# A change to a kernel

A Trainium2 kernel in raw Bass. Each change is traced through the code before it is run; then its result is given, and at the end why.

## The inputs

From the reference program:

~~~python
D_MODEL = 1024
BATCH = 1
SEQ = 512
DEPTH = 2
DEC_BATCH = 8
DEC_SEQ = 4
PAST_LEN = 2048
PAGE_SIZE = 128
HEAD_DIM = 64
NSA_W = D_MODEL // 2
GM_W = D_MODEL // 4
POOL_W = D_MODEL // 4
MIX_W = NSA_W + GM_W + POOL_W
N_HEADS = NSA_W // HEAD_DIM
N_KV_HEADS = 2
GROUP = N_HEADS // N_KV_HEADS
CMP_STRIDE = 16
CMP_LEN = 2 * CMP_STRIDE
CMP_HID = HEAD_DIM
SLC_BLOCK = 64
SLC_TOPK = 16
WINDOW = 512
WIN_QB = 128
SLC_QC = 32
FORCE_SCORE = 1.0e4
ROPE_THETA = 10000.0
SCALE = HEAD_DIM ** -0.5
GM_HEADS = GM_W // HEAD_DIM
GM_CHUNK = 128
POOL_GROUPS = 4
POOL_GW = POOL_W // POOL_GROUPS
POOL_WINDOWS = (2, 4, 8, 16)
POOL_HIST = max(POOL_WINDOWS) - 1
D_FF = 256 * ((8 * D_MODEL // 3 + 255) // 256)
ALPHA = (2 * DEPTH) ** 0.25
BETA = (8 * DEPTH) ** -0.25
LN_EPS = 1e-5
Q_W = N_HEADS * HEAD_DIM
KV_W = 2 * N_KV_HEADS * HEAD_DIM
GATE_W = 3 * N_HEADS
N_IN = SPLITS[-1] + POOL_W
kernel_name = 'nsa_gmlp_pool_hybrid_step'
~~~

The reference program's inputs, by name, type and shape:

~~~text
x_prompt: float32 [1, 512, 1024]
x_sample: float32 [8, 4, 1024]
cache_kv_cmp: float32 [2, 160, 128, 2, 2, 64]
cache_kv_slc: float32 [2, 160, 128, 2, 2, 64]
state_kv_win: float32 [2, 8, 512, 2, 2, 64]
state_pool: float32 [2, 8, 15, 256]
page_table: int32 [8, 16]
ln_g: float32 [2, 3, 1024]
ln_b: float32 [2, 3, 1024]
ffn_w_in: float32 [2, 2, 1024, 5632]
ffn_w_out: float32 [2, 2, 2816, 1024]
w_in: float32 [2, 1024, 2072]
w_o: float32 [2, 1024, 1024]
cmp_pe: float32 [2, 2, 32, 64]
cmp_w1: float32 [2, 2, 32, 64, 64]
cmp_w2: float32 [2, 2, 64, 64]
gm_ln_g: float32 [2, 256]
gm_ln_b: float32 [2, 256]
gm_ws: float32 [2, 4, 128, 128]
gm_b: float32 [2, 4, 128]
pool_w: float32 [2, 4, 64, 64]
pool_scale: float32 [2, 256]
~~~

## The kernel

This version passes the check below. Parts that the changes do not touch are left out, as marked.

~~~python
import numpy as np
import concourse.bass as bass
from concourse import mybir
from contextlib import ExitStack
F32 = mybir.dt.float32
BF16 = mybir.dt.bfloat16
I32 = mybir.dt.int32
ACT = mybir.ActivationFunctionType
ALU = mybir.AluOpType
X = mybir.AxisListType.X
ds = bass.ds
P = 128
DEPTH, D, DFF = 2, 1024, 2816
TP, B, TS = 512, 8, 4
NS = B * TS
T = TP + NS
TH = T // 2
KD, KF = D // P, DFF // P
PAST, PAGE, NPG = 2048, 128, 16
HD, SCALE = 64, 64 ** -0.5
ALPHA = (2 * DEPTH) ** 0.25
EPS, NEG = 1e-5, -1e30
CW, NCH = 352, 6
PJW = CW * NCH
# ... lines 25 to 30 stand in the diff
NC_S, NC_P = PAST // 16 - 1, TP // 16 - 1
NTOP = 13
WINS = (2, 4, 8, 16)
NWI, NWO, NCR = 50, 22, 18
CR_DMAS = 4 * NPG + 1 + 2 * 2 * NPG + 2 * 2 * NPG
# ... lines 36 to 50 left out
def at(l, per_layer, n):
    return l * per_layer + n
def build(nc, x_in, wi, wo, cmp_t, slc_k, slc_v, win_k, win_v, win_rows, hist_rows, table, par, consts, tri,
          o_x, o_cmp_p, o_cmp_s, o_slc_p, o_slc_s, o_win_p, o_win_s, o_pool_p, o_pool_s, o_gv):
    ctx = ExitStack()
    sb = lambda n, s, d=F32: ctx.enter_context(nc.sbuf_tensor(n, s, d))
    sem = lambda n: ctx.enter_context(nc.semaphore(n))
    with ctx:
        x = sb("x", [P, KD, T])
        R = sb("R", [P, KD * T])
        WI = sb("WI", [P, 2, 16, P])
        WO = sb("WO", [P, 2, KF * P])
        H = sb("H", [P, KF * T])
        CR = sb("CR", [P, 2, 4096])
        qT = sb("qT", [P, 4, TP])
        kT = sb("kT", [P, 2, TP])
        knew = sb("knew", [P, 2, NS])
        Qblk = sb("Qblk", [P, B, 2, TS, 4])
        kcT = sb("kcT", [P, B, NC_S])
        vc = sb("vc", [P, B, P])
        hidb = sb("hidb", [HD, 4, 2, P])
        OT = sb("OT", [P, 3, 4, NS])
        Z = sb("Z", [P, 3264])
        C = sb("C", [P, NCONST])
        PR = sb("PR", [P, NPAR])
        TRI = sb("TRI", [P, 2, P], BF16)
        peb = sb("peb", [HD, 2])
        sm = sb("sm", [P, 192])
        pt_sb = sb("pt_sb", [1, B * NPG], I32)
        PS = ctx.enter_context(nc.psum_tensor("PS", [P, 8, 512], F32))
        cat = R[:, :].rearrange("p (k t) -> p k t", k=KD)
        h = H[:, :].rearrange("p (k t) -> p k t", k=KF)
        pj = H[:, 0:5 * PJW].rearrange("p (t c) -> p t c", t=5)
# ... lines 84 to 88 left out
        mu, rs = Z[:, 2 * T:3 * T], Z[:, 3 * T:4 * T]
        ysum, qsum = Z[:, 4 * T:5 * T], Z[:, 5 * T:6 * T]
# ... lines 91 to 103 stand in the diff
        def cst(n, rows=P):
            a, w = CONST[n]
            return C[0:rows, a:a + w]
# ... lines 107 to 109 left out
        ident = cst("ident")
        ones = cst("ones")
# ... lines 112 to 115 left out
        expand = WI[0:32, 1, :, :]
# ... lines 117 to 119 left out
        wi_full = [sem("wi_full0"), sem("wi_full1")]
        wo_full = [sem("wo_full0"), sem("wo_full1")]
        cr_full = [sem("cr_full0"), sem("cr_full1")]
        wi_done, wo_done, cr_freed = sem("wi_done"), sem("wo_done"), sem("cr_freed")
# ... lines 124 to 134 left out
        w2_ready, kc_ready = sem("w2_ready"), sem("kc_ready")
        sm_pe, sm_dve, sm_act, sm_toact = sem("sm_pe"), sem("sm_dve"), sem("sm_act"), sem("sm_toact")
        sk_ready, sk_freed = sem("sk_ready"), sem("sk_freed")
        cp_pe, cp_dve, cp_act, cp_toact = sem("cp_pe"), sem("cp_dve"), sem("cp_act"), sem("cp_toact")
        sc_ready, nm_ready, p_ready, pt_ready = sem("sc_ready"), sem("nm_ready"), sem("p_ready"), sem("pt_ready")
        ptc_ready, pv_done, o_freed = sem("ptc_ready"), sem("pv_done"), sem("o_freed")
# ... lines 141 to 250 left out
        def _(pe):
            def mm(out, lhsT, rhs, start, stop):
                return nc.tensor.matmul(out, lhsT, rhs, start=start, stop=stop, skip_group_check=True)
# ... lines 254 to 361 left out
            def compress_beside(l):
                def beside(i, p, after):
                    base = at(l, 18, 0) + 4 * i
                    if not after:
                        pe.wait_ge(cr_full[p], 16 * (at(l, CR_DMAS, NPG) + NPG * i))
# ... lines 367 to 372 left out
                    if not after:
                        pe.drain().then_inc(cr_freed, 1)
                return beside
            def compress_prompt(l):
                base = at(l, 18, 16)
                pe.wait_ge(tr_freed, at(l, 10, 10 + 2))
# ... lines 379 to 492 stand in the diff
                        last = mm(PS[:, 4 * kv + t, g * NC_P:(g + 1) * NC_P],
                                  qT[kv * HD:kv * HD + HD, g, t * P:(t + 1) * P],
                                  kcTp[kv * HD:kv * HD + HD, :], g == 0, True)
                last.then_inc(cp_pe, 1)
                for t in range(NT):
                    pe.wait_ge(cp_dve, at(l, 9, 1 + 2 * t))
                    for hh in range(8):
                        o = 512 + t * 248 + (hh % 2 * 4 + hh // 2) * NC_P
                        last = nc.tensor.transpose(PS[0:NC_P, 4 + hh // 4, hh % 4 * P:(hh % 4 + 1) * P],
                                                   R[:, o:o + NC_P], ident)
                    last.then_inc(cp_pe, 1)
                    pe.wait_ge(cp_dve, at(l, 9, 2 + 2 * t))
                    for hh in range(8):
                        kv = hh % 2
# ... lines 507 to 542 stand in the diff
                for u in range(64 + 2):
                    if u < 64:
                        scores(u)
                    if 1 <= u <= 64:
# ... lines 547 to 552 stand in the diff
                    r = ROWS[t]
                    w = (prm("ws") if t < NT else prm("wss", NS)).rearrange("p (h t) -> p h t", h=4)
# ... lines 555 to 559 left out
            def pooling(l):
# ... lines 561 to 564 left out
                for g in range(4):
                    c0 = C_P + g * HD
# ... lines 567 to 600 left out
            def mixer_out(l):
# ... lines 602 to 604 left out
                with pe.Fori(0, 2) as i:
                    for p in range(2):
# ... lines 607 to 614 left out
                        pe.drain().then_inc(wi_done, 1)
            pe.sem_inc(wi_done, 2)
            pe.sem_inc(w2_ready, 2)
            pe.sem_inc(wo_done, 2)
            pe.sem_inc(cr_freed, 2)
# ... lines 620 to 623 left out
            with pe.Fori(0, DEPTH) as l:
# ... lines 625 to 627 left out
                ln_stats(l, 0)
# ... lines 629 to 638 stand in the diff
                mixer_out(l)
# ... lines 640 to 644 left out
        def _(act):
            def af(out, in_, func, **kw):
                return nc.scalar.activation(out, in_, func, **kw)
            def ffn_in(l, f):
                with act.Fori(0, KF // 2) as i:
                    for p in range(2):
                        act.wait_ge(wi_done, at(l, NWI, (KF + 6) * f + p + 3) + 2 * i)
                        act.wait_ge(gu_freed, at(l, 44, 22 * f + p + 1) + 2 * i)
                        af(sil[:, p, :, :], PS[:, 4 * p:4 * p + 2, 0:TH], ACT.Silu).then_inc(sil_ready, 1)
# ... lines 654 to 669 left out
            def project(l):
# ... lines 671 to 677 left out
                act.drain()
# ... lines 679 to 683 left out
            def gelu(base, v, n):
                act.wait_ge(hp_ready, base + v + 1)
                act.wait_ge(w2_ready, base + v + 1)
                af(hidb[:, 2 + v % 2, :, 0:n], hidb[:, 0, :, 0:n], ACT.Gelu_apprx_tanh,
                   bias=peb[:, v % 2:v % 2 + 1]).then_inc(hid_ready, 1)
            def compress_pe(l):
                act.wait_ge(pe_ready, at(l, 1, 1))
                af(peb[:, :], PS[0:HD, 7, 0:2], ACT.Copy)
                act.drain().then_inc(peb_ready, 1)
            def compress_beside(l):
                def beside(i, p):
# ... lines 695 to 713 stand in the diff
                    n = (u // 16 + 1) * P
# ... lines 715 to 722 stand in the diff
                    for a in range(2):
                        last = af(cat[g % 2 * HD:g % 2 * HD + HD, 6 + g // 2, a * TH:(a + 1) * TH],
                                  PS[0:HD, (7, 4)[a], 0:TH], ACT.Copy, scale=prm("ps", HD)[:, g:g + 1])
                    last.then_inc(pl_done, 1)
            act.sem_inc(hid_ready, 1)
            act.sem_inc(x_ready, 1)
            with act.Fori(0, DEPTH) as l:
# ... lines 730 to 735 left out
                act.wait_ge(con_loaded, 32)
# ... lines 737 to 743 stand in the diff
                ln(l, 1)
# ... lines 745 to 748 left out
        def _(dve):
            V = nc.vector
            def settle():
                dve.drain()
            def tt(out, a, b, op):
                return V.tensor_tensor(out, a, b, op)
            def ffn_in(l, f):
                with dve.Fori(0, KF // 2) as i:
                    for p in range(2):
                        dve.wait_ge(sil_ready, at(l, 44, 22 * f + p + 1) + 2 * i)
                        V.scalar_tensor_tensor(h[:, ds(2 * i + p, 1), :].rearrange("p o (a t) -> p (o a) t", a=2),
                                               sil[:, p, :, :], 0.5, PS[:, 4 * p + 2:4 * p + 4, 0:TH],
                                               ALU.mult, ALU.mult).then_inc(gu_freed, 1)
# ... lines 762 to 889 left out
            def compressed(base, v, n, b):
# ... lines 891 to 899 left out
                last.then_inc(kc_ready, 1)
# ... lines 901 to 913 left out
            def take_out(br, scaled):
# ... lines 915 to 921 stand in the diff
                            last = tt(dst, src.rearrange("p b (t g) -> p b t g", g=4),
                                      rd.rearrange("p b (t g) -> p b t g", g=4), ALU.mult)
# ... lines 924 to 1045 stand in the diff
            def merge(r, t, src, tmp):
                out = pj[0:r, t, 0:512].rearrange("p (g h d) -> p g h d", g=4, h=2)
                t4 = tmp.rearrange("p (g h d) -> p g h d", g=4, h=2)
                for br in range(3):
                    tt(out if br == 0 else t4, src(br), gate(r, t, br), ALU.mult)
                    settle()
                    if br:
                        tt(out, out, t4, ALU.add)
                        settle()
            def prompt_compressed(l):
                dve.wait_ge(cp_pe, at(l, 9, 1))
                for t in range(NT):
                    for kv in range(2):
                        o = 512 + t * 248 + kv * 124
                        tt(R[:, o:o + 124].rearrange("p (h n) -> p h n", h=4),
                           PS[:, 4 * kv + t, 0:124].rearrange("p (h n) -> p h n", h=4),
                           cst("cadd")[:, t * 31:(t + 1) * 31].rearrange("p (o n) -> p o n", o=1)
                           .to_broadcast([P, 4, NC_P]), ALU.add)
                settle()
                sc = R[:, 512:512 + 992].rearrange("p (u n) -> p u n", u=32)
                m32 = Z[:, 0:32]
                mb = lambda: m32.rearrange("p (u o) -> p u o", o=1).to_broadcast([P, 32, NC_P])
                V.tensor_reduce(m32, sc, X, ALU.max)
                settle()
# ... lines 1070 to 1076 stand in the diff
                for t in range(NT):
                    s3 = R[:, 512 + t * 248:512 + (t + 1) * 248].rearrange("p (h n) -> p h n", h=8)
                    V.scalar_tensor_tensor(s3, cst("cadd")[:, t * 31:(t + 1) * 31].rearrange("p (o n) -> p o n", o=1)
                                           .to_broadcast([P, 8, NC_P]), -1.0, s3, ALU.is_ge, ALU.mult)
                settle()
                tt(sc, sc, mb(), ALU.mult).then_inc(cp_dve, 1)
                for t in range(NT):
                    dve.wait_ge(cp_pe, at(l, 9, 2 + 2 * t))
                    V.tensor_copy(R[0:NC_P, 1536:2560].rearrange("p (a n) -> p a n", a=2), PS[0:NC_P, 4:6, :])\
                        .then_inc(cp_dve, 1)
                    dve.wait_ge(cp_pe, at(l, 9, 3 + 2 * t))
# ... lines 1088 to 1121 stand in the diff
                    if 1 <= u <= 64:
# ... lines 1123 to 1128 stand in the diff
                    dve.wait_ge(gm_ready, at(l, 5, t + 1))
                    b = (prm("gmb") if t < NT else prm("gmbs", NS)).rearrange("p (h o) -> p h o", o=1)\
                        .to_broadcast([r, 4, HD])
                    tmp = Z[0:r, 1088:1344].rearrange("p (h d) -> p h d", h=4)
# ... lines 1133 to 1135 left out
                    tt(u, u, Z[0:r, 1088:1344], ALU.mult).then_inc(gm_done, 1)
                    settle()
            def pooling(l):
                for g in range(4):
# ... lines 1140 to 1144 left out
                    dve.drain().then_inc(pd_done, 1)
            def turn_rows(l):
                for k in range(6):
# ... lines 1148 to 1150 left out
                    dve.drain().then_inc(ct_done, 1)
            for s, n in ((gu_freed, 2), (y_added, 2), (pj_freed, 5), (tr_freed, 2), (cm_freed, 2), (kc_ready, 2),
                         (sk_freed, 2)):
                dve.sem_inc(s, n)
# ... lines 1155 to 1158 left out
            with dve.Fori(0, DEPTH) as l:
                ffn_in(l, 0)
                add_y(l, 0, compress_beside(l))
                ln(l, 0)
                rope(l)
# ... lines 1164 to 1172 stand in the diff
                add_y(l, 1)
                ln(l, 1)
# ... lines 1175 to 1202 left out
    c0, s0 = 16 * np.arange(P)[:, None], 64 * np.arange(32)[None]
# ... lines 1204 to 1214 left out
    put("idx", np.tile(np.arange(30), (P, 1)))
    put("eps", np.full((P, 1), EPS))
    return c
def kernel(**inputs):
# ... lines 1219 to 1223 left out
    L = DEPTH
# ... lines 1225 to 1293 left out
    kv = lambda n, b, s: o[n].reshape(L, b, s, 2, 2, HD)
# ... lines 1295 to 1297 left out
~~~

## The check

Each version is built for the chip and then run in the instruction-level simulator with its race detector on. The run must end, and the outputs must be finite and agree with the reference within bounds. A version can fail by a data race, a semaphore race, a deadlock, NaN or inf, wrong values, a read of memory that it has not written, or a refusal by the build. The simulator fills memory that was never written with NaN and refuses most reads of bytes that still belong to an earlier tile.

## Change 1, to the kernel above

~~~diff
--- before.py
+++ after.py
@@ -25,6 +25,7 @@
 C_KV, C_GT, C_U, C_V, C_P = 512, 1280, 1304, 1560, 1816
 NT = TP // P
 ROWS = [P] * NT + [NS]
+SAMPLE_AT = (0, 3, 6, 9, 14, 17, 20, 24, 27, 30, 33, 35, 37, 39, 42, 45, 48, 52, 55, 58, 62)
 NPHYS = B * NPG * 5 // 4
 LOT = 8
 NW = 4
@@ -91,13 +92,14 @@
         pbuf = Z[:, 0:1024].rearrange("p (a n) -> p a n", a=2)
         ptbuf = Z[:, 1024:2048].rearrange("p (a n) -> p a n", a=2)
         Madd = Z[:, 2048:3072].rearrange("p (c r) -> p c r", c=NPG)
-        colx, diag, rden = Z[:, 0:256], Z[:, 256:512], Z[:, 512:768]
-        snew = Z[0:NS, 768:1024]
-        selb = Z[:, 1024:1280]
-        stmp = Z[:, 1280:1792]
+        W0 = WI[:, 0, :, :].rearrange("p k n -> p (k n)")
+        colx, diag, rden = W0[:, 0:256], W0[:, 256:512], W0[:, 512:768]
+        snew = W0[0:NS, 768:1024]
+        mtmp = W0[:, 1024:1536]
         den, nmx = sm[:, 0:64], sm[:, 64:128]
         w8 = sm[:, 128:136]
         s2 = sm[:, 136:144]
+        s3 = sm[:, 190:192]
         gst = sm[:, 144:174].rearrange("p (t s) -> p t s", t=5)
         gmv = sm[:, 174:184].rearrange("p (t s) -> p t s", t=5)
         grs = sm[:, 184:189]
@@ -379,114 +381,118 @@
                 for v in range(2):
                     pe.wait_ge(cm_freed, base + v + 1)
                     hidden(v, True)
-                pe.drain().then_inc(wi_done, 1)
                 for v in range(2):
                     compressed(base, v, NC_P)
-            def sample_softmax_and_pv(l, s0, d0, state_pv, br):
-                pe.wait_ge(sm_dve, at(l, 18, d0))
-                for a in range(2):
-                    last = nc.tensor.transpose(PS[:, 0, a * P:(a + 1) * P], colx[:, a * P:(a + 1) * P], ident)
-                last.then_inc(sm_pe, 1)
-                pe.wait_ge(sm_dve, at(l, 18, d0 + 1))
-                mm(PS[:, 1, 0:256], ones, diag, True, True).then_inc(sm_pe, 1)
-                pe.wait_ge(sm_dve, at(l, 18, d0 + 2))
-                mm(PS[:, 0, 0:256], ones, colx, True, True).then_inc(sm_pe, 1)
-                mm(PS[:, 2, 0:256], pj[0:NS, NT, C_KV + 256 * (br + 1) + P:C_KV + 256 * (br + 1) + 2 * P], snew,
-                   True, False)
-                state_pv()
-            def sample_attention(l):
+            def cmp_scores(l):
                 pe.wait_ge(kc_ready, at(l, 18, 18 + 2))
                 for b in range(B):
-                    last = mm(PS[0:NC_S, 0, b * 32:(b + 1) * 32], kcT[:, b, :], Qblk[:, b, :, :, :], True, True)
+                    last = mm(PS[0:NC_S, 6, b * 32:(b + 1) * 32], kcT[:, b, :], Qblk[:, b, :, :, :], b == 0, True)
                 last.then_inc(sm_pe, 1)
+            def cmp_turn(l):
                 pe.wait_ge(sm_dve, at(l, 18, 1))
                 for a in range(2):
-                    last = nc.tensor.transpose(PS[:, 1, a * NC_S:(a + 1) * NC_S], R[0:NC_S, a * P:(a + 1) * P],
+                    last = nc.tensor.transpose(PS[:, 7, a * NC_S:(a + 1) * NC_S], R[0:NC_S, a * P:(a + 1) * P],
                                                ident[0:NC_S, 0:NC_S])
                 last.then_inc(sm_pe, 1)
+            def cmp_turn_back(l):
                 pe.wait_ge(sm_dve, at(l, 18, 2))
                 for a in range(2):
-                    last = nc.tensor.transpose(PS[0:NC_S, 0, a * P:(a + 1) * P],
+                    last = nc.tensor.transpose(PS[0:NC_S, 6, a * P:(a + 1) * P],
                                                R[:, 256 + a * NC_S:256 + (a + 1) * NC_S], ident)
                 last.then_inc(sm_pe, 1)
+            def cmp_output(l):
                 pe.wait_ge(sm_dve, at(l, 18, 3))
-                mm(PS[0:64, 1, 0:32], R[0:NC_S, 768:832], cst("selmap", NC_S), True, True)
+                mm(PS[0:64, 7, 0:32], R[0:NC_S, 768:832], cst("selmap", NC_S), True, True)
                 for b in range(B):
-                    last = mm(PS[:, 2, b * 32:(b + 1) * 32], vc[0:NC_S, b, :], R[0:NC_S, 512 + b * 32:544 + b * 32],
+                    last = mm(PS[:, 5, b * 32:(b + 1) * 32], vc[0:NC_S, b, :], R[0:NC_S, 512 + b * 32:544 + b * 32],
                               b == 0, True)
                 last.then_inc(sm_pe, 1)
+            def turn_selection(l):
                 pe.wait_ge(sm_dve, at(l, 18, 4))
                 own(pe)
-                nc.tensor.transpose(PS[0:32, 1, 0:64], R[0:64, 832:864], ident[0:64, 0:64]).then_inc(sm_pe, 1)
+                nc.tensor.transpose(PS[0:32, 7, 0:64], R[0:64, 832:864], ident[0:64, 0:64]).then_inc(sm_pe, 1)
+            def expand_selection(l):
                 pe.wait_ge(sm_dve, at(l, 18, 5))
                 pe.wait_ge(wi_full[1], 16 * at(l, NWI // 2, KF // 2 + 1))
                 for c in range(NPG):
-                    last = mm(PS[:, 3 + c // 8, c % 8 * 64:c % 8 * 64 + 64], expand[:, c, :], R[0:32, 864:928],
+                    last = mm(PS[:, 6 + c // 8, c % 8 * 64:c % 8 * 64 + 64], expand[:, c, :], R[0:32, 864:928],
                               c % 8 == 0, True)
                 last.then_inc(sm_pe, 1)
-                pe.drain().then_inc(wi_done, 1)
+            def win_scores(l):
+                pe.wait_ge(sm_dve, at(l, 18, 6))
                 pe.wait_ge(cr_full[0], 16 * at(l, CR_DMAS, 4 * NPG + 1))
                 for b in range(B):
                     for c in range(NW):
-                        last = mm(PS[:, 5 + b // 4, (b % 4 * NW + c) * 32:(b % 4 * NW + c + 1) * 32],
-                                  CR[:, 0, b * 512 + c * P:b * 512 + (c + 1) * P], Qblk[:, b, :, :, :],
-                                  b % 4 == 0 and c == 0, True)
-                last.then_inc(cr_freed, 1)
-                mm(PS[0:NS, 7, 0:256], knew[:, 1, :], Qblk[:, :, :, :, :], True, True).then_inc(sm_pe, 1)
-                def win_pv():
-                    pe.wait_ge(cr_full[1], 16 * at(l, CR_DMAS, 4 * NPG + 1))
-                    pw = R[:, 0:1024].rearrange("p (c r) -> p c r", c=NW)
-                    for b in range(B):
-                        for c in range(NW):
-                            last = mm(PS[:, 2, b * 32:(b + 1) * 32], CR[:, 1, (b * NW + c) * P:(b * NW + c + 1) * P],
-                                      pw[:, c, b * 32:(b + 1) * 32], False, b == B - 1 and c == NW - 1)
+                        mm(PS[:, 6 + b // 4, (b % 4 * NW + c) * 32:(b % 4 * NW + c + 1) * 32],
+                           CR[:, 0, b * 512 + c * P:b * 512 + (c + 1) * P], Qblk[:, b, :, :, :],
+                           b % 4 == 0 and c == 0, True)
+                mm(PS[0:NS, 5, 0:256], knew[:, 1, :], Qblk[:, :, :, :, :], True, True).then_inc(sm_pe, 1)
+                pe.drain().then_inc(cr_freed, 1)
+            def turn_maxima(l, d):
+                pe.wait_ge(sm_dve, at(l, 18, d))
+                for a in range(2):
+                    last = nc.tensor.transpose(PS[:, 6, a * P:(a + 1) * P], colx[:, a * P:(a + 1) * P], ident)
+                last.then_inc(sm_pe, 1)
+            def spread_maxima(l, d):
+                pe.wait_ge(sm_dve, at(l, 18, d))
+                mm(PS[:, 7, 0:256], ones, diag, True, True).then_inc(sm_pe, 1)
+            def denominators(l, d):
+                pe.wait_ge(sm_dve, at(l, 18, d))
+                mm(PS[:, 6, 0:256], ones, colx, True, True).then_inc(sm_pe, 1)
+            def new_values(l, br, stop):
+                c0 = C_KV + 256 * (br + 1) + P
+                return mm(PS[:, 5, 0:256], pj[0:NS, NT, c0:c0 + P], snew, True, stop)
+            def win_values(l):
+                new_values(l, 1, False)
+                pe.wait_ge(cr_full[1], 16 * at(l, CR_DMAS, 4 * NPG + 1))
+                pw = R[:, 0:1024].rearrange("p (c r) -> p c r", c=NW)
+                for b in range(B):
+                    for c in range(NW):
+                        last = mm(PS[:, 5, b * 32:(b + 1) * 32], CR[:, 1, (b * NW + c) * P:(b * NW + c + 1) * P],
+                                  pw[:, c, b * 32:(b + 1) * 32], False, b == B - 1 and c == NW - 1)
+                last.then_inc(sm_pe, 1)
+                pe.drain().then_inc(cr_freed, 1)
+            def slc_scores(l, j):
+                p = j % 2
+                if j == 0:
+                    pe.wait_ge(sm_dve, at(l, 18, 11))
+                pe.wait_ge(cr_full[p], 16 * at(l, CR_DMAS, 4 * NPG + 1 + 2 * NPG * (j // 2 + 1)))
+                for q in range(2):
+                    b = 2 * j + q
+                    pe.wait_ge(sk_freed, at(l, 8, b + 1))
+                    for c in range(NPG):
+                        last = mm(PS[:, 6 + q, c * 32:(c + 1) * 32], CR[:, p, (q * NPG + c) * P:(q * NPG + c + 1) * P],
+                                  Qblk[:, b, :, :, :], c == 0, True)
+                    last.then_inc(sk_ready, 1)
+                pe.drain().then_inc(cr_freed, 1)
+            def slc_new_scores(l):
+                mm(PS[0:NS, 5, 0:256], knew[:, 0, :], Qblk[:, :, :, :, :], True, True).then_inc(sm_pe, 1)
+            def slc_values(l, j):
+                p = j % 2
+                if j == 0:
+                    new_values(l, 0, False)
+                pe.wait_ge(cr_full[p], 16 * at(l, CR_DMAS, 8 * NPG + 1 + 2 * NPG * (j // 2 + 1)))
+                pv = R[:, 0:4096].rearrange("p (c r) -> p c r", c=NPG)
+                for q in range(2):
+                    r = slice((2 * j + q) * 32, (2 * j + q + 1) * 32)
+                    for c in range(NPG):
+                        last = mm(PS[:, 5, r], CR[:, p, (q * NPG + c) * P:(q * NPG + c + 1) * P],
+                                  pv[:, c, r], False, j == 3 and q == 1 and c == NPG - 1)
+                if j == 3:
                     last.then_inc(sm_pe, 1)
-                    pe.drain().then_inc(cr_freed, 1)
-                sample_softmax_and_pv(l, 8, 7, win_pv, 1)
-                with pe.Fori(0, 2) as i:
-                    for p in range(2):
-                        pe.wait_ge(cr_full[p], 16 * (at(l, CR_DMAS, 6 * NPG + 1) + 2 * NPG * i))
-                        for q in range(2):
-                            v = 2 * p + q
-                            pe.wait_ge(sk_freed, at(l, 8, v + 1) + 4 * i)
-                            for c in range(NPG):
-                                last = mm(PS[:, 5 + q, c * 32:(c + 1) * 32],
-                                          CR[:, p, (q * NPG + c) * P:(q * NPG + c + 1) * P],
-                                          Qblk[:, ds(4 * i + v, 1), :, :, :], c == 0, True)
-                            last.then_inc(sk_ready, 1)
-                        pe.drain().then_inc(cr_freed, 1)
-                mm(PS[0:NS, 7, 0:256], knew[:, 0, :], Qblk[:, :, :, :, :], True, True).then_inc(sm_pe, 1)
-                def slc_pv():
-                    ps = R[:, 0:4096].rearrange("p (c r) -> p c r", c=NPG)
-                    with pe.Fori(0, 2) as i:
-                        for p in range(2):
-                            pe.wait_ge(cr_full[p], 16 * (at(l, CR_DMAS, 10 * NPG + 1) + 2 * NPG * i))
-                            for q in range(2):
-                                for c in range(NPG):
-                                    r = ds((4 * i + 2 * p + q) * 32, 32)
-                                    last = mm(PS[:, 2, r], CR[:, p, (q * NPG + c) * P:(q * NPG + c + 1) * P],
-                                              ps[:, c, r], False, c == NPG - 1)
-                            last.then_inc(cr_freed, 1)
-                    mm(PS[:, 2, 0:256], pj[0:NS, NT, C_KV + 256 + P:C_KV + 256 + 2 * P], snew, False, True)\
-                        .then_inc(sm_pe, 1)
-                pe.wait_ge(sm_dve, at(l, 18, 11))
-                pe.wait_ge(sm_dve, at(l, 18, 12))
-                for a in range(2):
-                    last = nc.tensor.transpose(PS[:, 0, a * P:(a + 1) * P], colx[:, a * P:(a + 1) * P], ident)
-                last.then_inc(sm_pe, 1)
-                pe.wait_ge(sm_dve, at(l, 18, 13))
-                mm(PS[:, 1, 0:256], ones, diag, True, True).then_inc(sm_pe, 1)
-                pe.wait_ge(sm_dve, at(l, 18, 14))
-                mm(PS[:, 0, 0:256], ones, colx, True, True).then_inc(sm_pe, 1)
-                mm(PS[:, 2, 0:256], ident, R[:, 4096:4352], True, False)
-                slc_pv()
+                pe.drain().then_inc(cr_freed, 1)
+            def turn_outputs(l):
                 pe.wait_ge(sm_dve, at(l, 18, 15))
                 for br in range(3):
                     for g in range(4):
-                        last = nc.tensor.transpose(PS[0:NS, 3 + br, g * P:(g + 1) * P], OT[:, br, g, :], ident)
+                        last = nc.tensor.transpose(PS[0:NS, 5 + br, g * P:(g + 1) * P], OT[:, br, g, :], ident)
                 last.then_inc(sm_pe, 1)
+            def give_back(l):
+                pe.wait_ge(sm_dve, at(l, 18, 18))
+                pe.wait_ge(o_freed, at(l, 8, 8))
+                pe.drain().then_inc(wi_done, 2)
             def prompt_compressed(l):
-                pe.wait_ge(sm_dve, at(l, 18, 18))
+                pe.wait_ge(kc_ready, at(l, 18, 18 + 2))
                 for t in range(NT):
                     for hh in range(8):
                         g, kv = hh // 2, hh % 2
@@ -507,36 +513,36 @@
                         last = mm(PS[:, 6, hh * HD:(hh + 1) * HD], R[0:NC_P, 1536 + hh * P:1536 + (hh + 1) * P],
                                   vcp[0:NC_P, kv * HD:kv * HD + HD], hh == 0, True)
                     last.then_inc(cp_pe, 1)
-            def prompt_attention(l):
+            def prompt_attention(l, pieces):
                 def unit(u):
                     g8, hh = u // 8, u % 8
                     return g8 // 2, g8 % 2, hh % 2, hh // 2
                 def scores(u):
                     t, br, kv, g = unit(u)
                     n = (t + 1) * P
-                    if u >= 3:
-                        pe.wait_ge(p_ready, at(l, 64, u - 2))
+                    if u >= 2:
+                        pe.wait_ge(p_ready, at(l, 64, u - 1))
                     r = slice(kv * HD, kv * HD + HD)
-                    mm(PS[:, u % 3, 0:n], qT[r, g, t * P:(t + 1) * P], kT[r, br, 0:n], True, False)
-                    mm(PS[:, u % 3, n - P:n], TRI[:, 1, :], TRI[:, 0, :], False, True).then_inc(sc_ready, 1)
+                    mm(PS[:, u % 2, 0:n], qT[r, g, t * P:(t + 1) * P], kT[r, br, 0:n], True, False)
+                    mm(PS[:, u % 2, n - P:n], TRI[:, 1, :], TRI[:, 0, :], False, True).then_inc(sc_ready, 1)
                 def turn(u):
                     t, br, kv, g = unit(u)
                     pe.wait_ge(p_ready, at(l, 64, u + 1))
                     if u >= 2:
                         pe.wait_ge(ptc_ready, at(l, 64, u - 1))
                     for c in range(t + 1):
-                        last = nc.tensor.transpose(PS[:, 3 + u % 2, c * P:(c + 1) * P],
+                        last = nc.tensor.transpose(PS[:, 2 + u % 2, c * P:(c + 1) * P],
                                                    pbuf[:, u % 2, c * P:(c + 1) * P], ident)
                     last.then_inc(pt_ready, 1)
                 def times_v(u):
                     t, br, kv, g = unit(u)
                     g8, hh = u // 8, u % 8
                     pe.wait_ge(ptc_ready, at(l, 64, u + 1))
-                    if hh == 0 and g8 >= 2:
-                        pe.wait_ge(o_freed, at(l, 8, g8 - 1))
+                    if hh == 0 and g8 >= 1:
+                        pe.wait_ge(o_freed, at(l, 8, g8))
                     c0 = C_KV + 256 * (br + 1) + P + kv * HD
                     for c in range(t + 1):
-                        last = mm(PS[:, 5 + g8 % 2, hh * HD:(hh + 1) * HD], ptbuf[:, u % 2, c * P:(c + 1) * P],
+                        last = mm(PS[:, 4, hh * HD:(hh + 1) * HD], ptbuf[:, u % 2, c * P:(c + 1) * P],
                                   pj[:, c, c0:c0 + HD], hh == 0 and c == 0, c == t)
                     last.then_inc(pv_done, 1)
                 pe.wait_ge(cp_dve, at(l, 9, 9))
@@ -547,6 +553,8 @@
                         turn(u - 1)
                     if u >= 2:
                         times_v(u - 2)
+                    if u in pieces:
+                        pieces[u]()
             def gating(l):
                 pe.wait_ge(gv_ready, at(l, 1, 1))
                 for t in range(5):
@@ -629,10 +637,22 @@
                 project(l)
                 rows_to_cols(l)
                 compress_prompt(l)
-                sample_attention(l)
                 prompt_compressed(l)
-                prompt_attention(l)
-                pe.wait_ge(o_freed, at(l, 8, 8))
+                prompt_attention(l, {
+                    SAMPLE_AT[0]: lambda: cmp_scores(l), SAMPLE_AT[1]: lambda: cmp_turn(l),
+                    SAMPLE_AT[2]: lambda: cmp_turn_back(l), SAMPLE_AT[3]: lambda: cmp_output(l),
+                    SAMPLE_AT[4]: lambda: turn_selection(l), SAMPLE_AT[5]: lambda: expand_selection(l),
+                    SAMPLE_AT[6]: lambda: win_scores(l), SAMPLE_AT[7]: lambda: turn_maxima(l, 7),
+                    SAMPLE_AT[8]: lambda: spread_maxima(l, 8),
+                    SAMPLE_AT[9]: lambda: (denominators(l, 9), win_values(l)),
+                    SAMPLE_AT[10]: lambda: slc_scores(l, 0), SAMPLE_AT[11]: lambda: slc_scores(l, 1),
+                    SAMPLE_AT[12]: lambda: slc_scores(l, 2),
+                    SAMPLE_AT[13]: lambda: (slc_scores(l, 3), slc_new_scores(l)),
+                    SAMPLE_AT[14]: lambda: turn_maxima(l, 12), SAMPLE_AT[15]: lambda: spread_maxima(l, 13),
+                    SAMPLE_AT[16]: lambda: (denominators(l, 14), slc_values(l, 0)),
+                    SAMPLE_AT[17]: lambda: slc_values(l, 1), SAMPLE_AT[18]: lambda: slc_values(l, 2),
+                    SAMPLE_AT[19]: lambda: slc_values(l, 3), SAMPLE_AT[20]: lambda: turn_outputs(l)})
+                give_back(l)
                 gating(l)
                 pooling(l)
                 turn_rows(l)
@@ -695,19 +715,18 @@
                     for v in (2 * p, 2 * p + 1):
                         gelu(at(l, 18, 0) + 4 * i, v, NC_S)
                 return beside
-            def sample_attention(l):
-                act.wait_ge(sm_toact, at(l, 4, 1))
+            def cmp_exp(l):
+                act.wait_ge(sm_toact, at(l, 4, 2))
                 for a in range(2):
-                    last = af(R[:, 256 + a * NC_S:256 + (a + 1) * NC_S], PS[:, 1, a * NC_S:(a + 1) * NC_S], ACT.Exp,
+                    last = af(R[:, 256 + a * NC_S:256 + (a + 1) * NC_S], PS[:, 7, a * NC_S:(a + 1) * NC_S], ACT.Exp,
                               bias=s2[:, 2 + a:3 + a], scale=SCALE, accum_out=s2[:, 4 + a:5 + a])
                 last.then_inc(sm_act, 1)
-                act.wait_ge(sm_toact, at(l, 4, 2))
-                af(R[:, 0:1024], R[:, 0:1024], ACT.Exp, scale=SCALE)
+            def cols_exp(l, n, k):
+                act.wait_ge(sm_toact, at(l, 4, k))
+                af(R[:, 0:256 * n], R[:, 0:256 * n], ACT.Exp, scale=SCALE)
                 af(snew, snew, ACT.Exp, scale=SCALE).then_inc(sm_act, 1)
-                act.wait_ge(sm_toact, at(l, 4, 3))
-                af(R[:, 0:4096], R[:, 0:4096], ACT.Exp, scale=SCALE)
-                af(snew, snew, ACT.Exp, scale=SCALE).then_inc(sm_act, 1)
-                act.wait_ge(sm_toact, at(l, 4, 4))
+            def prompt_compressed(l):
+                act.wait_ge(sm_toact, at(l, 4, 1))
                 af(R[:, 512:512 + 992], R[:, 512:512 + 992], ACT.Exp, scale=SCALE).then_inc(sm_act, 1)
             def prompt_attention(l):
                 for u in range(64):
@@ -715,8 +734,14 @@
                     act.wait_ge(nm_ready, at(l, 64, u + 1))
                     if u >= 2:
                         act.wait_ge(pt_ready, at(l, 64, u - 1))
-                    af(pbuf[:, u % 2, 0:n], PS[:, u % 3, 0:n], ACT.Exp, bias=nmx[:, u:u + 1], scale=SCALE,
+                    af(pbuf[:, u % 2, 0:n], PS[:, u % 2, 0:n], ACT.Exp, bias=nmx[:, u:u + 1], scale=SCALE,
                        accum_out=den[:, u:u + 1]).then_inc(p_ready, 1)
+                    if u == SAMPLE_AT[1] + 1:
+                        cmp_exp(l)
+                    if u == SAMPLE_AT[8] + 1:
+                        cols_exp(l, NW, 3)
+                    if u == SAMPLE_AT[15] + 1:
+                        cols_exp(l, NPG, 4)
             def pooling(l):
                 for g in range(4):
                     act.wait_ge(pl_ready, at(l, 4, g + 1))
@@ -737,7 +762,7 @@
                 af(grs, gmv[:, :, 1], ACT.Sqrt, bias=cst("eps")).then_inc(gstd_ready, 1)
                 for v in range(2):
                     gelu(at(l, 18, 16), v, NC_P)
-                sample_attention(l)
+                prompt_compressed(l)
                 prompt_attention(l)
                 pooling(l)
                 squares(l, 1)
@@ -915,7 +940,7 @@
                 for kv in range(2):
                     s = slice(kv * HD, (kv + 1) * HD)
                     for b in range(1):
-                        src = PS[s, 2, 0:256].rearrange("p (b h r) -> p b h r", b=B, h=2)[:, :, kv, :]
+                        src = PS[s, 5, 0:256].rearrange("p (b h r) -> p b h r", b=B, h=2)[:, :, kv, :]
                         dst = OT[s, br, :, :].rearrange("p g (b t) -> p b t g", b=B)
                         if scaled:
                             rd = rden[s, :].rearrange("p (b h r) -> p b h r", b=B, h=2)[:, :, kv, :]
@@ -924,122 +949,129 @@
                         else:
                             last = V.tensor_copy(dst, src.rearrange("p b (t g) -> p b t g", g=4))
                 return last
-            def chunk_softmax(l, n, s0, t0):
-                sc = R[:, 0:n * 256].rearrange("p (c r) -> p r c", c=n)
-                V.tensor_reduce(colx, sc, X, ALU.max)
+            def col_maxima(l, n, k):
+                V.tensor_reduce(colx, R[:, 0:n * 256].rearrange("p (c r) -> p r c", c=n), X, ALU.max)
                 settle()
                 tt(colx[0:NS, :], colx[0:NS, :], snew, ALU.max).then_inc(sm_dve, 1)
-                dve.wait_ge(sm_pe, at(l, 17, s0 + 1))
-                V.tensor_reduce(s2[:, 0:2], PS[:, 0, 0:256].rearrange("p (a n) -> p a n", a=2), X, ALU.max)
+            def on_diagonal(l, k):
+                dve.wait_ge(sm_pe, at(l, 17, k))
+                V.tensor_reduce(s2[:, 0:2], PS[:, 6, 0:256].rearrange("p (a n) -> p a n", a=2), X, ALU.max)
                 settle()
                 for a in range(2):
                     last = V.tensor_scalar(diag[:, a * P:(a + 1) * P], ident, s2[:, a:a + 1], None, ALU.mult)
                 last.then_inc(sm_dve, 1)
-                dve.wait_ge(sm_pe, at(l, 17, s0 + 2))
-                V.tensor_copy(rden, PS[:, 1, 0:256])
+            def less_maxima(l, n, k):
+                dve.wait_ge(sm_pe, at(l, 17, k))
+                V.tensor_copy(rden, PS[:, 7, 0:256])
                 settle()
                 sr = R[:, 0:n * 256].rearrange("p (c r) -> p c r", c=n)
                 tt(sr, sr, rden.rearrange("p (o r) -> p o r", o=1).to_broadcast([P, n, 256]), ALU.subtract)
                 tt(snew, snew, rden[0:NS, :], ALU.subtract)
-                settle()
-                dve.sem_inc(sm_toact, 1)
-                dve.wait_ge(sm_act, at(l, 4, t0))
-                V.tensor_reduce(colx, sc, X, ALU.add)
+                dve.drain().then_inc(sm_toact, 1)
+            def col_sums(l, n, k):
+                dve.wait_ge(sm_act, at(l, 4, k))
+                V.tensor_reduce(colx, R[:, 0:n * 256].rearrange("p (c r) -> p r c", c=n), X, ALU.add)
                 settle()
                 tt(colx[0:NS, :], colx[0:NS, :], snew, ALU.add).then_inc(sm_dve, 1)
-                dve.wait_ge(sm_pe, at(l, 17, s0 + 3))
-                V.reciprocal(rden, PS[:, 0, 0:256])
-                settle()
-            def sample_attention(l):
+            def reciprocals(l, k):
+                dve.wait_ge(sm_pe, at(l, 17, k))
+                V.reciprocal(rden, PS[:, 6, 0:256])
+                settle()
+            def cmp_scores(l):
                 dve.wait_ge(sm_pe, at(l, 17, 1))
-                V.tensor_copy(R[0:NC_S, 0:256], PS[0:NC_S, 0, 0:256]).then_inc(sm_dve, 1)
+                V.tensor_copy(R[0:NC_S, 0:256], PS[0:NC_S, 6, 0:256]).then_inc(sm_dve, 1)
+            def cmp_maxima(l):
                 dve.wait_ge(sm_pe, at(l, 17, 2))
-                V.tensor_reduce(s2[:, 0:2], PS[:, 1, 0:2 * NC_S].rearrange("p (a n) -> p a n", a=2), X, ALU.max)
+                V.tensor_reduce(s2[:, 0:2], PS[:, 7, 0:2 * NC_S].rearrange("p (a n) -> p a n", a=2), X, ALU.max)
                 settle()
                 V.tensor_scalar(s2[:, 2:4], s2[:, 0:2], -SCALE, None, ALU.mult).then_inc(sm_toact, 1)
-                dve.wait_ge(sm_act, at(l, 4, 1))
+            def cmp_normalise(l):
+                dve.wait_ge(sm_act, at(l, 4, 2))
                 V.reciprocal(s2[:, 6:8], s2[:, 4:6])
                 settle()
                 for a in range(2):
                     pr = R[:, 256 + a * NC_S:256 + (a + 1) * NC_S]
                     last = V.tensor_scalar(pr, pr, s2[:, 6 + a:7 + a], None, ALU.mult)
                 last.then_inc(sm_dve, 1)
+            def cmp_columns(l):
                 dve.wait_ge(sm_pe, at(l, 17, 3))
-                V.tensor_copy(R[0:NC_S, 512:768], PS[0:NC_S, 0, 0:256])
+                V.tensor_copy(R[0:NC_S, 512:768], PS[0:NC_S, 6, 0:256])
                 settle()
                 V.tensor_reduce(R[0:NC_S, 768:832], R[0:NC_S, 512:768].rearrange("p (r g) -> p r g", g=4), X, ALU.add)\
                     .then_inc(sm_dve, 1)
+            imp, sel = R[0:64, 928:960], R[0:64, 832:864]
+            g3 = R[0:64, 1024:1924].rearrange("p (j i) -> p j i", i=30)
+            e3 = R[0:64, 1924:2824].rearrange("p (j i) -> p j i", i=30)
+            row = lambda a: a.rearrange("p (o i) -> p o i", o=1).to_broadcast([64, 30, 30])
+            col = lambda a: a.rearrange("p (j o) -> p j o", o=1).to_broadcast([64, 30, 30])
+            def rank_ties(l):
                 dve.wait_ge(sm_pe, at(l, 17, 4))
                 take_out(0, False)
-                imp = R[0:64, 928:960]
-                V.tensor_copy(imp, PS[0:64, 1, 0:32])
-                settle()
-                g3 = R[0:64, 1024:1924].rearrange("p (j i) -> p j i", i=30)
-                e3 = R[0:64, 1924:2824].rearrange("p (j i) -> p j i", i=30)
-                row = lambda a: a.rearrange("p (o i) -> p o i", o=1).to_broadcast([64, 30, 30])
-                col = lambda a: a.rearrange("p (j o) -> p j o", o=1).to_broadcast([64, 30, 30])
-                ix = cst("idx", 64)
-                cnt, cnt2 = R[0:64, 960:990], R[0:64, 990:1020]
-                sel = R[0:64, 832:864]
+                V.tensor_copy(imp, PS[0:64, 7, 0:32])
+                settle()
                 tt(g3, row(imp[:, 1:31]), col(imp[:, 1:31]), ALU.is_equal)
-                tt(e3, row(ix), col(ix), ALU.is_lt)
+                tt(e3, row(cst("idx", 64)), col(cst("idx", 64)), ALU.is_lt)
                 settle()
                 tt(e3, e3, g3, ALU.mult)
                 settle()
+            def rank(l):
                 tt(g3, row(imp[:, 1:31]), col(imp[:, 1:31]), ALU.is_gt)
                 settle()
                 tt(g3, g3, e3, ALU.add)
                 V.memset(sel, 1.0)
                 settle()
-                V.tensor_reduce(cnt, g3, X, ALU.add)
-                settle()
-                V.tensor_scalar(sel[:, 1:31], cnt, NTOP - 0.5, None, ALU.is_lt).then_inc(sm_dve, 1)
+                V.tensor_reduce(R[0:64, 960:990], g3, X, ALU.add)
+                settle()
+                V.tensor_scalar(sel[:, 1:31], R[0:64, 960:990], NTOP - 0.5, None, ALU.is_lt).then_inc(sm_dve, 1)
+            def selection(l):
                 dve.wait_ge(sm_pe, at(l, 17, 5))
-                V.tensor_copy(R[0:32, 864:928], PS[0:32, 1, 0:64]).then_inc(sm_dve, 1)
+                V.tensor_copy(R[0:32, 864:928], PS[0:32, 7, 0:64]).then_inc(sm_dve, 1)
+            def selection_mask(l):
                 dve.wait_ge(sm_pe, at(l, 17, 6))
-                V.tensor_scalar(Madd.rearrange("p (a c) r -> p a (c r)", a=2), PS[:, 3:5, :], 1.0, -NEG,
+                V.tensor_scalar(Madd.rearrange("p (a c) r -> p a (c r)", a=2), PS[:, 6:8, :], 1.0, -NEG,
                                 ALU.subtract, ALU.mult)
-                settle()
+                dve.drain().then_inc(sm_dve, 1)
+            def win_scores(l):
                 dve.wait_ge(sm_pe, at(l, 17, 7))
                 sw = R[:, 0:1024].rearrange("p (c b r) -> p c b r", c=NW, b=B)
                 for a in range(2):
                     V.tensor_copy(sw[:, :, 4 * a:4 * a + 4, :],
-                                  PS[:, 5 + a, :].rearrange("p (b c r) -> p c b r", b=4, c=NW))
-                tt(snew, PS[0:NS, 7, 0:256], cst("nadd", NS), ALU.add)
+                                  PS[:, 6 + a, :].rearrange("p (b c r) -> p c b r", b=4, c=NW))
+                tt(snew, PS[0:NS, 5, 0:256], cst("nadd", NS), ALU.add)
                 settle()
                 tt(sw[:, 0, :, :], sw[:, 0, :, :],
                    cst("wadd").rearrange("p (o r) -> p o r", o=1).to_broadcast([P, B, 32]), ALU.add)
                 settle()
-                dve.sem_inc(sm_dve, 1)
-                chunk_softmax(l, NW, 7, 2)
+                col_maxima(l, NW, 6)
+            def win_output(l):
+                reciprocals(l, 10)
                 dve.sem_inc(sm_dve, 1)
                 dve.wait_ge(sm_pe, at(l, 17, 11))
                 take_out(2, True)
-                settle()
-                dve.sem_inc(sm_dve, 1)
-                with dve.Fori(0, 4) as i:
-                    for q in range(2):
-                        dve.wait_ge(sk_ready, at(l, 8, q + 1) + 2 * i)
-                        b = 2 * i + q
-                        mb = Madd[:, :, ds(b * 8, 8)].rearrange("p c (r o) -> p c r o", o=1)\
-                            .to_broadcast([P, NPG, 8, 4])
-                        tt(R[:, 0:4096].rearrange("p (c r g) -> p c r g", c=NPG, g=4)[:, :, ds(b * 8, 8), :],
-                           PS[:, 5 + q, :].rearrange("p (c r g) -> p c r g", c=NPG, g=4), mb, ALU.add)\
-                            .then_inc(sk_freed, 1)
-                V.memset(R[:, 4096:4352], 0.0)
+                dve.drain().then_inc(sm_dve, 1)
+            def slc_scores(l, j):
+                for q in range(2):
+                    b = 2 * j + q
+                    dve.wait_ge(sk_ready, at(l, 8, b + 1))
+                    mb = Madd[:, :, b * 8:b * 8 + 8].rearrange("p c (r o) -> p c r o", o=1)\
+                        .to_broadcast([P, NPG, 8, 4])
+                    tt(R[:, 0:4096].rearrange("p (c r g) -> p c r g", c=NPG, g=4)[:, :, b * 8:b * 8 + 8, :],
+                       PS[:, 6 + q, :].rearrange("p (c r g) -> p c r g", c=NPG, g=4), mb, ALU.add)\
+                        .then_inc(sk_freed, 1)
+            def slc_new_scores(l):
                 dve.wait_ge(sm_pe, at(l, 17, 12))
-                tt(snew, PS[0:NS, 7, 0:256], cst("nadd", NS), ALU.add)
-                settle()
-                chunk_softmax(l, NPG, 12, 3)
+                tt(snew, PS[0:NS, 5, 0:256], cst("nadd", NS), ALU.add)
+                settle()
+                col_maxima(l, NPG, 11)
+            def slc_output(l):
                 dve.wait_ge(sm_pe, at(l, 17, 16))
                 take_out(1, True)
-                settle()
-                dve.sem_inc(sm_dve, 1)
+                dve.drain().then_inc(sm_dve, 1)
+            def sample_merge(l):
                 dve.wait_ge(sm_pe, at(l, 17, 17))
-                merge(NS, NT, lambda br: PS[0:NS, 3 + br, :].rearrange("p (g h d) -> p g h d", g=4, h=2),
-                      Z[0:NS, 0:512])
-                settle()
-                dve.sem_inc(sm_dve, 3)
+                merge(NS, NT, lambda br: PS[0:NS, 5 + br, :].rearrange("p (g h d) -> p g h d", g=4, h=2),
+                      mtmp[0:NS, :])
+                dve.drain().then_inc(sm_dve, 3)
             def gate(r, t, br):
                 return pj[0:r, t, C_GT:C_GT + 24].rearrange("p (h g b) -> p g h b", h=2, g=4)[:, :, :, br:br + 1]\
                     .to_broadcast([r, 4, 2, HD])
@@ -1070,7 +1102,7 @@
                 tt(sc, sc, mb(), ALU.subtract)
                 settle()
                 dve.sem_inc(sm_toact, 1)
-                dve.wait_ge(sm_act, at(l, 4, 4))
+                dve.wait_ge(sm_act, at(l, 4, 1))
                 V.tensor_reduce(m32, sc, X, ALU.add)
                 settle()
                 V.reciprocal(m32, m32)
@@ -1088,34 +1120,35 @@
                     tt(pj[:, t, 0:512].rearrange("p (g h d) -> p g h d", g=4, h=2),
                        PS[:, 6, :].rearrange("p (g h d) -> p g h d", g=4, h=2), gate(P, t, 0), ALU.mult)\
                         .then_inc(cp_dve, 1)
-            def prompt_attention(l):
+            def prompt_attention(l, pieces):
                 def maxima(u):
                     n = (u // 16 + 1) * P
                     dve.wait_ge(sc_ready, at(l, 64, u + 1))
-                    V.tensor_reduce(s2[:, u % 2:u % 2 + 1], PS[:, u % 3, 0:n], X, ALU.max)
+                    V.tensor_reduce(s3[:, u % 2:u % 2 + 1], PS[:, u % 2, 0:n], X, ALU.max)
                     settle()
-                    V.tensor_scalar(nmx[:, u:u + 1], s2[:, u % 2:u % 2 + 1], -SCALE, None, ALU.mult)\
+                    V.tensor_scalar(nmx[:, u:u + 1], s3[:, u % 2:u % 2 + 1], -SCALE, None, ALU.mult)\
                         .then_inc(nm_ready, 1)
                 def turned(u):
                     n = (u // 16 + 1) * P
                     dve.wait_ge(pt_ready, at(l, 64, u + 1))
                     if u >= 2:
                         dve.wait_ge(pv_done, at(l, 64, u - 1))
-                    V.tensor_copy(ptbuf[:, u % 2, 0:n], PS[:, 3 + u % 2, 0:n]).then_inc(ptc_ready, 1)
+                    V.tensor_copy(ptbuf[:, u % 2, 0:n], PS[:, 2 + u % 2, 0:n]).then_inc(ptc_ready, 1)
                 def merged(g8):
                     t, br = g8 // 2, g8 % 2
-                    dve.wait_ge(pv_done, at(l, 64, 8 * g8 + 8))
+                    dve.wait_ge(p_ready, at(l, 64, 8 * g8 + 8))
                     V.reciprocal(w8, den[:, 8 * g8:8 * g8 + 8])
                     settle()
                     gt = pj[:, t, C_GT:C_GT + 24].rearrange("p (h g b) -> p g h b", h=2, g=4)[:, :, :, br + 1]
                     w42 = w8.rearrange("p (g h) -> p g h", g=4)
                     tt(w42, w42, gt, ALU.mult)
                     settle()
-                    tmp = R[:, 0:512].rearrange("p (h d) -> p h d", h=8)
-                    tt(tmp, PS[:, 5 + g8 % 2, :].rearrange("p (h d) -> p h d", h=8),
+                    dve.wait_ge(pv_done, at(l, 64, 8 * g8 + 8))
+                    tt(mtmp.rearrange("p (h d) -> p h d", h=8), PS[:, 4, :].rearrange("p (h d) -> p h d", h=8),
                        w8.rearrange("p (h o) -> p h o", o=1).to_broadcast([P, 8, HD]), ALU.mult)
+                    dve.drain().then_inc(o_freed, 1)
+                    tt(pj[:, t, 0:512], pj[:, t, 0:512], mtmp, ALU.add)
                     settle()
-                    tt(pj[:, t, 0:512], pj[:, t, 0:512], R[:, 0:512], ALU.add).then_inc(o_freed, 1)
                 for u in range(64 + 2):
                     if u < 64:
                         maxima(u)
@@ -1123,6 +1156,8 @@
                         turned(u - 1)
                     if u >= 2 and (u - 2) % 8 == 7:
                         merged((u - 2) // 8)
+                    if u in pieces:
+                        pieces[u]()
             def gating(l):
                 for t in range(5):
                     r = ROWS[t]
@@ -1164,9 +1199,20 @@
                 rows_to_cols(l)
                 gv_norm(l)
                 compress_prompt(l)
-                sample_attention(l)
                 prompt_compressed(l)
-                prompt_attention(l)
+                A = SAMPLE_AT
+                prompt_attention(l, {
+                    A[0] + 1: lambda: cmp_scores(l), A[1] + 1: lambda: cmp_maxima(l), A[2]: lambda: cmp_normalise(l),
+                    A[2] + 1: lambda: cmp_columns(l), A[3] + 1: lambda: rank_ties(l), A[4] - 1: lambda: rank(l),
+                    A[4] + 1: lambda: selection(l), A[5] + 1: lambda: selection_mask(l),
+                    A[6] + 1: lambda: win_scores(l), A[7] + 1: lambda: on_diagonal(l, 8),
+                    A[8] + 1: lambda: less_maxima(l, NW, 9), A[9]: lambda: col_sums(l, NW, 3),
+                    A[9] + 1: lambda: win_output(l), A[10] + 1: lambda: slc_scores(l, 0),
+                    A[11] + 1: lambda: slc_scores(l, 1), A[12] + 1: lambda: slc_scores(l, 2),
+                    A[13] + 1: lambda: (slc_scores(l, 3), slc_new_scores(l)),
+                    A[14] + 1: lambda: on_diagonal(l, 13), A[15] + 1: lambda: less_maxima(l, NPG, 14),
+                    A[16]: lambda: col_sums(l, NPG, 4), A[16] + 1: lambda: reciprocals(l, 15),
+                    A[19] + 1: lambda: slc_output(l), A[20] + 1: lambda: sample_merge(l)})
                 gating(l)
                 pooling(l)
                 turn_rows(l)
~~~

### Trace

1. Hunks in order.
- Header: `SAMPLE_AT` gets 21 unit indices.
- Views: `colx, diag, rden, snew` move from Z into `W0 = WI[:, 0]`. `mtmp` is W0 columns 1024:1536, and `s3` is sm 190:192.
- PE: `compress_prompt` loses `drain().then_inc(wi_done, 1)`. The sample attention becomes pieces on banks 5, 6 and 7. `give_back` adds 2 to `wi_done`.
- PE prompt attention: scores on banks 0 and 1, transposes on 2 and 3, output on bank 4. The waits on `p_ready` and `o_freed` are one tighter.
- ACT: `prompt_compressed` takes `sm_toact` 1. The three sample exps take 2, 3 and 4 at u = 4, 28 and 46.
- DVE: the same split; `merged` writes `mtmp` and increments `o_freed` before its last add; pieces are called by u.

2. sm columns: gst ends at 174, gmv at 184, grs at 189, and s3 is 190:192 of 192. Nothing overlaps. `s2` remains for the sample pieces, so interleaving with `maxima` does not clobber it.

3. `sm_pe` counted on PE: cmp_scores 1, turn 2, turn back 3, output 4, selection 5, expand 6, window scores 7, maxima 8, spread 9, denominators 10, window values 11, new scores 12, maxima 13, spread 14, denominators 15, values 16, outputs 17. The DVE waits are 1 to 17 in that order. The counts agree.

4. `sm_dve` on DVE: cmp_scores 1, normalise 2, columns 3, rank 4, selection 5, mask 6, window col_maxima 7, diagonal 8, sums 9, the bare inc 10, window output 11, slc col_maxima 12, diagonal 13, sums 14, slc_output 15, merge 18. The PE waits match, `give_back` at 18 included. `cr_freed` gets window 2, scores 4 and values 4, ten as before; with the eight beside increments that is NCR = 18.

5. Can the interleave deadlock? First trips: PE at u=3 runs `cmp_turn`, DVE at u=4 `cmp_maxima`, ACT `cmp_exp` after exp 4, DVE at u=6 normalises, and PE at u=6 waits for 2 after issuing scores(6), turn(5) and times_v(4). DVE at u=6 needs only those. Middle: PE at u=30 waits for `sm_dve` 9. DVE at u=30 needs scores(30), turn(29) and the ACT exp issued after unit 28, all ahead. Last: PE at u=62 issues turn_outputs after 15, which DVE gave at u=59; DVE merges at 63. Dictionary keys 1, 4, 6, 7, 10, 13, 15, 18, 21, 25, 28, 30, 31, 34, 36, 38, 40, 43, 46, 48, 49, 59, 63 are distinct. No cycle appears in the printed engines.

6. Bank 4 output: `times_v` for g8=1 starts at u=10 and waits for `o_freed` 1. DVE `merged(0)` runs at u=9 and waits for `pv_done` 8, given by PE at u=9. The drain puts the increment after the read of bank 4. Scores on bank u%2: scores(2) waits for `p_ready` 1, and exp 0 itself follows `nm_ready`, so both readers of bank 0 are past.

7. Banks 5 to 7: window scores in 6, 7 follow `sm_dve` 6, whose drain follows the mask read of 6:8. `win_values` starts bank 5 after 9, past the DVE read of new scores. `slc_new_scores` overwrites bank 5 after 11, past `take_out(2)`. `slc_values` follows 14. `slc_scores` for b=2 needs `sk_freed` 3, two of which are the initial credit, so b=0 was read. The DVE reads there are PSUM with SBUF, one PSUM input each, which is legal. Each bank-5 group starts once with `start=True`, which by the Trainium skill's PSUM page clears the bank's bits, and later matmuls land on distinct or already written columns.

8. Who owns W0 while it is scratch? WI slot 0 holds the compression weights, read by `hidden(v, True)`. The first DVE write is `mtmp` in `merged(0)`, after `cp_pe` waits, so PE is past them. The next load of slot 0 is item 24 (22 FFN items, compression, `expand`, then mixer weights). By the counts, slot 0 opens after item 22 is released. With the removed drains that now comes from `give_back`, so slot 0 stays unloaded until then. Its loader is in lines left out.

9. Does `give_back` cover every reader of W0? It is
`pe.wait_ge(sm_dve, at(l, 18, 18))`, `pe.wait_ge(o_freed, at(l, 8, 8))`, `pe.drain().then_inc(wi_done, 2)`.
`sm_dve` 18 is given at DVE u=63. `merged(7)` runs at u=65, since (65-2)%8 = 7. So only `o_freed` speaks for `merged(7)`. Its tail is
`dve.drain().then_inc(o_freed, 1)`
`tt(pj[:, t, 0:512], pj[:, t, 0:512], mtmp, ALU.add)`
`settle()`.
The eighth increment fires after the product is in `mtmp` but before the add that reads it. PE then adds 2 to `wi_done`, and the mixer weight DMA may write WI[:, 0], including columns 1024:1536, while DVE reads them. In the earlier code the temporary was R and `o_freed` came on the add itself.

10. Does another edge order them? After `merged(7)` PE goes on to `gating`, but `wi_done` has already risen. The drain precedes the add and says nothing of it. `settle()` after it carries no semaphore. For merges 0 to 6 the early increment only frees bank 4, which is right; `mtmp` is reused on DVE after `settle()`. So the hole is at the eighth merge, in each layer. Whether the unseen loader waits on some later DVE semaphore before item 24 cannot be read; the unchanged loader was written for a slot that PE released much earlier, so it had no reason to.

11. Remaining places. ptbuf against gating's Z temporary 1088:1344: `merged(7)` waited for `pv_done` 64, so PE has read it. `expand` in slot 1 is read before `give_back`. If the weight loads shared a queue ahead of the CR loads, holding slot 0 this long could hang; those lines are left out and are not guessed at.

12. Weighing: counters, banks and interleave hold. The fault met on the printed lines is the read of `mtmp` by the last add of `merged(7)`, unordered with the DMA that `give_back` lets into WI slot 0. The add is short against DMA latency, so values may come out right, but a race detector should flag the missing edge. A hang through the unseen loader order ranks second. The forecast is a data race.

Verdict before the run: it fails with a data race (chance of passing: 10 in 100).

### Result

The version failed with a data race.

~~~text
RaceCondition: Single-core race (core 0)
WRITE(WI) without proper synchronization with prior op READ(WI) which is DVE instruction #626, but this WRITE is only synchronized with DVE instructions through #625. The current op is SDMA packets on HWDGE queue of SP (qSPDynamicHW) engines 0,1,2,3,4,5,6,7,8,9,10,11,12,13,14,15 (#428 on engine 0).
Prior Instruction I-6576 : DVE TensorTensor out=[dt.float32@H_set+6336:[[11968, 128], [1, 512]]] in=[dt.float32@H_set+6336:[[11968, 128], [1, 512]], dt.float32@WI_set+1024:[[4096, 128], [1, 512]]] op=AluOpType.add 
Current Instruction I-1590 :  SP DMACopy out=[dt.float32@WI_set:[[4096, 128], [1, 2048]], R64[SP_bcreg0_lo:SP_bcreg0_hi]] in=[dt.float32@wi_dram_set:R[SP_tmp_1588][[2048, 128], [1, 2048]], R64[SP_bcreg0_lo:SP_bcreg0_hi]] queue=qSPDynamicHW mode=Copy oob_is_err=True cce_op=AluOpType.bypass single_packet=False ant_dge_precooked=True  update:S[wi_full0]+=16
~~~

## Trying a fix

Step 9 found it. DVE #626 is the add of `merged(7)` reading `mtmp` at WI+1024; the drain's eighth `o_freed` covers only through #625, so SP load #428 may overwrite slot 0. The repair moves that last increment onto the add.

~~~diff
--- before.py
+++ after.py
@@ -1147,6 +1147,10 @@
                     tt(mtmp.rearrange("p (h d) -> p h d", h=8), PS[:, 4, :].rearrange("p (h d) -> p h d", h=8),
                        w8.rearrange("p (h o) -> p h o", o=1).to_broadcast([P, 8, HD]), ALU.mult)
-                    dve.drain().then_inc(o_freed, 1)
-                    tt(pj[:, t, 0:512], pj[:, t, 0:512], mtmp, ALU.add)
+                    if g8 < 7:
+                        dve.drain().then_inc(o_freed, 1)
+                        tt(pj[:, t, 0:512], pj[:, t, 0:512], mtmp, ALU.add)
+                    else:
+                        settle()
+                        tt(pj[:, t, 0:512], pj[:, t, 0:512], mtmp, ALU.add).then_inc(o_freed, 1)
                     settle()
                 for u in range(64 + 2):
~~~

`give_back` waits for `o_freed` 8, which now follows the completed add, so the load into slot 0 is ordered after the last reader of `mtmp`. Merges 0 to 6 still free bank 4 early, and the layer still gives eight counts. No wait is added, and none stands between the drain and the add, so no new cycle arises. The other users of W0 reach PE through `sm_dve`. The remaining risk is a later fault that the race hid, such as one in left-out lines. Chance of passing: 85 in 100.

The patched version passed the check.

The run confirms that counting the last add closes the race; it was not run on a chip. The patch cures the fault. It gives up the early eighth release of bank 4, and the printed waiter on that count is `give_back`. Merges 0 to 6 keep the overlap. Another place would be a separate DVE count after `merged(7)`, which `give_back` would await.

## Why change 1 failed

The deciding rule is that the increment a refill waits for must follow the buffer's last read, unless another wait orders the refill after that read. Before the change the temporary lay in R, which the WI load does not write, and `o_freed` sat on the add itself. The message shows no other edge for this pair, so on a chip new weights could enter the sum.

The trace in hindsight. The forecast was right, and step 9 decided it. The message names neither `merged(7)` nor `give_back`; the patch, which moves only the eighth increment, bears both out.

Step 12 is false in "The add is short against DMA latency": the Trainium skill's VectorE page measures an fp32 `tensor_tensor` of N=512 at 691 ns, and its DMA page gives about 0.6 µs to the first byte on HWDGE. The two are comparable.

Steps 8 and 10 rested on the left-out loader. The result settles that doubt: no later DVE semaphore guards the load. Step 11's possible hang through the loader order did not appear in the patched version, which keeps the same `give_back`.

To carry over. When a temporary moves into a buffer that a DMA refills, check that the increment the refill waits for follows the last read of the temporary, or that another wait orders the refill after that read. Here the increment was placed for the last read of a PSUM bank, which came earlier.
